# A change to a kernel

A Trainium2 kernel in raw Bass. Each change is traced through the code before it is run; then its result is given, and at the end why.

## The inputs

From the reference program:

~~~python
D_MODEL = 1024
BATCH = 1
SEQ = 1024
DEPTH = 1
DEC_BATCH = 8
DEC_SEQ = 16
PAST_LEN = 512
CHUNK = 64
PLE_DIM = 256
EPS = 1e-6
N_BRANCH = 3
SC_WIDTH = D_MODEL
SC_KERNEL = 3
SSM_INNER = 2 * D_MODEL
SSM_HEAD_DIM = 64
SSM_HEADS = SSM_INNER // SSM_HEAD_DIM
SSM_GROUPS = 4
SSM_STATE = 128
SSM_CONV = 4
SSM_CONV_DIM = SSM_INNER + 2 * SSM_GROUPS * SSM_STATE
CF_WIDTH = D_MODEL
CF_KERNEL = 31
FF_DIM = 2816
FF_KERNEL = 3
OFF_SC = N_BRANCH * D_MODEL
OFF_Z = OFF_SC + 3 * SC_WIDTH
OFF_XBC = OFF_Z + SSM_INNER
OFF_DT = OFF_XBC + SSM_CONV_DIM
OFF_CF = OFF_DT + SSM_HEADS
N_IN = OFF_CF + 2 * CF_WIDTH
kernel_name = "hybrid_streaming_encoder_step"
~~~

The reference program's inputs, by name, type and shape:

~~~text
x_prompt: float32 [1, 1024, 1024]
x_sample: float32 [8, 16, 1024]
p_prompt: float32 [1, 1, 1024, 256]
p_sample: float32 [1, 8, 16, 256]
state_short_conv: float32 [1, 8, 2, 1024]
state_ssm_conv: float32 [1, 8, 3, 3072]
state_ssm: float32 [1, 8, 32, 64, 128]
state_cf_conv: float32 [1, 8, 30, 1024]
state_ffn_conv: float32 [1, 8, 2, 5632]
g_mix: float32 [1, 1024]
w_in: float32 [1, 1024, 13344]
sc_conv_w: float32 [1, 3, 1024]
w_sc_out: float32 [1, 1024, 1024]
ssm_conv_w: float32 [1, 4, 3072]
ssm_conv_b: float32 [1, 3072]
ssm_dt_bias: float32 [1, 32]
ssm_a_log: float32 [1, 32]
ssm_d: float32 [1, 32]
ssm_norm_g: float32 [1, 2048]
w_ssm_out: float32 [1, 2048, 1024]
cf_conv_w: float32 [1, 31, 1024]
cf_conv_b: float32 [1, 1024]
cf_ln_g: float32 [1, 1024]
cf_ln_b: float32 [1, 1024]
w_cf_out: float32 [1, 1024, 1024]
w_o: float32 [1, 1024, 1024]
g_ffn: float32 [1, 1024]
w_up: float32 [1, 1024, 5632]
ff_conv_w: float32 [1, 3, 5632]
ff_conv_b: float32 [1, 5632]
w_down: float32 [1, 2816, 1024]
g_ple: float32 [1, 1024]
w_ple_gate: float32 [1, 1024, 1024]
w_ple_proj: float32 [1, 256, 1024]
g_final: float32 [1024]
~~~

## The kernel

This version passes the check below. Parts that the changes do not touch are left out, as marked.

~~~python
from contextlib import ExitStack, contextmanager
import concourse.bass as bass
from concourse import mybir
F32 = mybir.dt.float32
F32R = mybir.dt.float32r
ALU = mybir.AluOpType
ACT = mybir.ActivationFunctionType
ds = bass.ds
P = 128
D = 1024
TP = 1024
NS, TS = 8, 16
T = TP + NS * TS
NB, BW = 3, T // 3
KD = D // P
HEADS, HD, GROUPS, NST = 32, 64, 4, 128
HG = HEADS // GROUPS
INNER = HEADS * HD
XBC = INNER + 2 * GROUPS * NST
# ... lines 20 to 23 left out
OFF_SC = 3 * D
OFF_Z = OFF_SC + 3 * D
OFF_XBC = OFF_Z + INNER
# ... lines 27 to 31 left out
CK = 31
CPAD = CK - 1
CSEG = CPAD + TS
CFW = CPAD + TP + NS * CSEG
FF_PARTS = (8, 8, 6)
TB_STATE, TB_TAPS, TB_LNG, TB_LNB, TB_GFFN, TB_GPLE, TB_NORM, TB_PROMPT = 0, 16, 19, 20, 21, 22, 23, 25
# ... lines 38 to 44 stand in the diff
    "once_in": (("small_in", 80), ("vs_store", 16), ("out_ssm_p", 16), ("vs_in", 16), ("gf_in", 16)),
    "states_out": (("cf_new_out", 576), ("conv_new_out", 256), ("ff_new_out", 128)),
    "op_in": (("ya_in", 128), ("yc_in", 128), ("yb1_in", 128), ("yb2_in", 128)),
    "op_rg": (("yb1_rg", 32), ("yb2_rg", 32)),
    "op_norm": (("yc_norm", 8), ("yb1_norm", 8), ("yb2_norm", 8)),
    "op_hi": (("ya_hi", 8), ("yc_hi", 8), ("yb1_hi", 8), ("yb2_hi", 8), ("wo_hi", 8)),
    "op_done": (("ya_op", 8), ("yc_op", 8), ("yb1_op", 8), ("yb2_op", 8), ("wo_op", 8)),
}
# ... lines 53 to 65 stand in the diff
    out.append(("gate", 4, "N", [("w_in", 0, 8, 2 * D + t * P, 2 * P) for t in range(2)]))
    out.append(("ya", 4, "M", [("w_sc_out", 0, 8, t * P, 2 * P) for t in range(2)]))
    out.append(("yc", 2, "N", [("w_cf_out", 0, 8, t * P, 4 * P) for t in range(4)]))
    out.append(("yb1", 2, "M", [("w_ssm_out", 0, 8, t * P, 4 * P) for t in range(4)]))
    out.append(("yb2", 4, "N", [("w_ssm_out", 8, 8, t * P, 2 * P) for t in range(2)]))
    out.append(("wo", 4, "M", [("w_o", 0, 8, t * P, 2 * P) for t in range(2)]))
    first = 0
# ... lines 73 to 81 left out
        for step, adds in steps:
# ... lines 83 to 86 left out
def past(name):
    return shared(name)[1]
class Done:
# ... lines 90 to 94 left out
    def wait(self, but=0):
        v = self.n - but
        self.eng.wait_ge(self.sem, v if self.i is None else self.i * self.per + v)
    def do(self, ins):
        self.mark(ins)
        self.wait()
    @contextmanager
    def loop(self, n, per):
        first = self.n
        with self.eng.Fori(0, n) as i:
            self.i, self.per = i, per
            yield i
            assert self.n - first == per, f"{self.n - first} instructions in an iteration"
        self.i, self.n = None, first + n * per
def cols(t, base, n):
    return t[:, ds(base, n)]
def seqs(t, base, pad, shift=0, n=TS):
    seg = pad + TS
    return cols(t, base + pad + TP, NS * seg).rearrange("p (s n) -> p s n", s=NS)[:, :, pad - shift:pad - shift + n]
def tile3(ap):
    return ap.rearrange("p (b n) -> p b n", b=NB)
def tail(ap):
    return ap.rearrange("p (s n) -> p s n", n=TS)
def build(nc, A, O):
    with ExitStack() as ctx:
        sems = {}
        def S(name):
            if name not in sems:
                sems[name] = ctx.enter_context(nc.semaphore(name))
            return sems[name]
        def step(name):
            return S(shared(name)[0])
        base = (nc.sbuf_base + 63) // 64 * 64
        top = [base]
        def at(name, shape, dt, offset):
            return nc.alloc_sbuf_tensor_at(name, shape, dt, offset=offset)
# ... lines 131 to 137 left out
        m_hi, m_at = take("m_hi", KD * T, F32R)
# ... lines 139 to 143 left out
        t_sc, _ = take("t_sc", KD * 32)
        t_xbc, _ = take("t_xbc", XBC // P * 32)
        t_ff, _ = take("t_ff", 2 * FK * 32)
        wide, wide_at = take("wide", 4 * PADW)
# ... lines 148 to 155 left out
        rows = [row0, row1]
        def wcol(k):
            return k * PADW
# ... lines 159 to 165 stand in the diff
        assert KD * CFW * 4 + 9216 + 4 * 4608 <= KD * T * 8
        x_tok = at("x_tok", [P, 9 * D], F32, m_at)
        xn_tok = [at(f"xn_tok{b}", [P, D], F32, m_at + 4096 * (9 + b)) for b in range(2)]
        xt_out = [at(f"xt_out{b}", [P, D], F32, m_at + 54784 + 4096 * b) for b in range(2)]
        g_row = at("g_row", [P, D], F32, m_at + 54784 + 4096 * 2)
# ... lines 171 to 190 left out
        after = [small(f"after{m}", P) for m in range(2)]
# ... lines 192 to 220 left out
        def pieces(s, buf, at_, pad):
            two = PS[:, 3 * s:3 * s + 2, 0:BW]
            return [(two, cols(buf, at_ + pad, 2 * BW).rearrange("p (b n) -> p b n", b=2)),
                    (PS[:, 3 * s + 2, 0:TP - 2 * BW], cols(buf, at_ + pad + 2 * BW, TP - 2 * BW)),
                    (PS[:, 3 * s + 2, TP - 2 * BW:BW].rearrange("p (s n) -> p s n", n=TS), seqs(buf, at_, pad))]
        def scratch(name, rows_, n=T):
            return nc.dram_tensor(name, (rows_, n), F32, kind="Internal").ap()
# ... lines 228 to 234 stand in the diff
        rg_d = scratch("rg_d", (GROUPS + 1) * P)
        gate_d = scratch("gate_d", 3 * D)
        acc_d = scratch("acc_d", D)
        h_d = scratch("h_d", D)
        def chunk(t, j):
            return t[ds(j * P, P), :]
# ... lines 241 to 247 left out
        def first(name):
            return phases[name][3]
# ... lines 250 to 255 left out
        ps_free = [S("ps_free0"), S("ps_free1")]
        def wait_tile(eng, q):
            eng.wait_ge(tile_done, q + 2)
# ... lines 259 to 261 left out
        def wait_freed(eng, name, t, i):
            s, b, per = freed(name, t)
            eng.wait_ge(ps_free[s], i * per + b)
        def free(name, t):
            return ps_free[(first(name) + t) % 2]
# ... lines 267 to 290 left out
        cf_new = at("cf_new", [P, 2304], F32, row0_at)
# ... lines 292 to 295 left out
        def _(sp):
# ... lines 297 to 305 left out
            sp.wait_ge(step("stage_zero"), past("stage_zero") + 2)
# ... lines 307 to 323 left out
            def after_loads(name):
                if name == "xbc0":
                    sp.wait_ge(step("cf_new"), past("cf_new") + 2)
                if name[:3] == "xbc" and name != "xbc3":
                    z = int(name[3])
                    for b in range(3 * z, min(3 * z + 3, NS)):
                        dst = O["cf_s"][0, b].rearrange("r (j q c) -> r j q c", q=4, c=32)
                        for qd in range(4):
                            src = cf_new[32 * qd:32 * qd + CPAD, 0:2048].rearrange("r (j s c) -> r j s c", j=KD, s=NS)
                            sp.dma_start(dst[:, :, qd, :], src[:, :, b, :]).then_inc(step("cf_new_out"), 16)
                if name == "xbc2":
                    save_rows("cf_new_out", cf_new[:, 2048:2304], KD, 0, O["cf_p"][0, 0])
                if name == "side0":
                    sp.wait_ge(step("conv_new"), past("conv_new") + 2)
                    save_rows("conv_new_out", conv_new[:, 0:768], 24, TC_STATE, O["xbc_s"][0].rearrange("s r c -> (s r) c"))
                    save_rows("conv_new_out", conv_new[:, 0:768], 24, TC_PROMPT, O["xbc_p"][0, 0])
                    save_rows("conv_new_out", conv_new[:, 768:1024], KD, TB_STATE, O["sc_s"][0].rearrange("s r c -> (s r) c"))
                    save_rows("conv_new_out", conv_new[:, 768:1024], KD, TB_PROMPT, O["sc_p"][0, 0])
                if name == "dn2":
                    sp.wait_ge(step("ff_new"), past("ff_new") + 1)
                    save_rows("ff_new_out", ff_new, 2 * FK, TF_STATE, O["ff_s"][0].rearrange("s r c -> (s r) c"))
                    save_rows("ff_new_out", ff_new, 2 * FK, TF_PROMPT, O["ff_p"][0, 0])
            for name, (n, operand, body, qb) in phases.items():
                if n == 1:
                    load_w(name, 0, 0)
                    continue
                if name == "xbc":
# ... lines 351 to 357 stand in the diff
                        load_w(name, t, i)
                after_loads(name)
            sp.wait_ge(step("cf_new_out"), past("cf_new_out") + 16 * 36)
# ... lines 361 to 363 left out
        def _(pe):
            pe.sem_inc(tile_done, 1)
            pe.sem_inc(S("y_ps"), 2)
# ... lines 367 to 374 left out
            def tile(name, t, i):
# ... lines 376 to 382 left out
                pe.wait_ge(ps_free[fs], i * per + fb - 1)
# ... lines 384 to 393 left out
            def side_unit(name, t, i, u):
                _, _, body, qb = phases[name]
                s = slot(name, t)
                if u == 0:
                    pe.wait_ge(w_lo_done, i * 2 + qb + t + 3)
                    fs, fb, per = freed(name, 1 - t)
                    pe.wait_ge(ps_free[fs], i * per + fb - (per if t == 0 else 0))
# ... lines 401 to 417 left out
            pe.wait_ge(step("ident_done"), past("ident_done") + 1)
# ... lines 419 to 575 left out
            def wrow(m):
                return wide[:, wcol(m):wcol(m) + T]
# ... lines 578 to 610 left out
            pe.wait_ge(S("fin_done"), 9)
# ... lines 612 to 620 left out
        def _(act):
            own = Done(act, S("act_own"))
            for s in range(2):
                act.sem_inc(ps_free[s], 1)
            for name in ("v_store", "xbc_store0", "xbc_store1", "yin_store0", "yin_store1", "gate_store0",
                         "gate_store1", "ys_store", "side_store", "rg_store", "y_store0", "y_store1", "acc_store0", "acc_store1", "h_store0", "h_store1"):
                act.sem_inc(S(name), 16)
# ... lines 628 to 633 left out
            def store(name, dst, src):
                act.dma_start(dst, src).then_inc(S(name), 16)
# ... lines 636 to 643 left out
            for z, (lo, hi) in enumerate(X_LOADS):
                src = A["x_sample"].rearrange("s t d -> (s t) d").unsqueeze(1) if lo == 8 else \
                    A["x_prompt"][0][lo * P:hi * P, :].rearrange("(c p) d -> p c d", p=P)
                act.dma_start(x_tok[:, lo * D:hi * D].rearrange("p (c d) -> p c d", d=D), src).then_inc(S(f"x_in{z}"), 16)
# ... lines 648 to 650 left out
            act.wait_ge(step("eps_done"), past("eps_done") + 1)
# ... lines 652 to 675 left out
            act.wait_ge(S("n_ready"), 9)
            with act.Fori(0, 8) as i:
                split_after("cf", 0, i)
# ... lines 679 to 716 stand in the diff
            wait_freed(act, "dt", 0, 0)
            act.wait_ge(step("cf_new_out"), past("cf_new_out") + 16 * 36)
            own.do(act.activation(row0[0:HEADS, :], dt_t[0:HEADS, :], ACT.Abs))
            own.do(act.activation(row0[0:HEADS, :], row0[0:HEADS, :], ACT.Exp, scale=-1.0))
# ... lines 721 to 735 stand in the diff
                    elif t % 3 == 1:
# ... lines 737 to 744 stand in the diff
                            .then_inc(S("sc_tap"), 1)
                    else:
# ... lines 747 to 758 stand in the diff
            act.wait_ge(step("ssd_region"), past("ssd_region") + 1)
            def load_block(c, b):
                src = xbc_d.rearrange("(k p) n -> p k n", p=P)[:, :, ds(c * P, P)]
# ... lines 762 to 764 left out
            def side_out(name, t, i, u):
# ... lines 766 to 768 left out
                else:
                    wait_tile(act, i * 2 + t + first(name))
                if u == 0:
                    act.wait_ge(S("side_store"), i * 32 + 16 * (chunks + t + 1))
                act.activation(side_row[:, u * BW:(u + 1) * BW], PS[:, SIDE_BANK, 0:BW], ACT.Copy)\
                    .then_inc(free(name, t) if u == 2 else S("side_out"), 1)
# ... lines 775 to 785 left out
            def exp_rows(k, par):
                act.wait_ge(S("cum_ps"), k + 1)
                act.wait_ge(S("y_ps"), k + 1)
                act.activation(ec[par][:, :], flat(2 * par, 2), ACT.Exp).then_inc(S("e_done"), 1)
            def exp_diffs(k, par):
                act.wait_ge(S("diff_done"), k + 1)
                act.activation(lm[par][:, :], lm[par][:, :], ACT.Exp).then_inc(S("l_done"), 1)
            load_block(0, 0)
            with act.Fori(0, 4) as i:
                for b in range(2):
                    c = i * 2 + b
                    act.wait_ge(S("blk_done"), c + 1)
                    act.wait_ge(S("y_done"), c * 4 + 1)
# ... lines 799 to 806 left out
                    for g in range(GROUPS):
                        act.wait_ge(S("y_done"), c * 4 + g + 2)
# ... lines 809 to 830 left out
            for g in range(GROUPS):
# ... lines 832 to 854 left out
                act.wait_ge(S("y_done"), 34 + g)
# ... lines 856 to 871 left out
            def wrow(m):
                return wide[:, wcol(m):wcol(m) + T]
# ... lines 874 to 877 left out
            with act.Fori(0, 4) as i:
                for t in range(4):
# ... lines 880 to 882 left out
                    act.dma_start(row0[:, :], chunk(y_d, j)).then_inc(S("y_in"), 16)
# ... lines 884 to 889 left out
                    act.activation(tile3(row1[:, :]), pset(slot("z", t)), ACT.Silu).then_inc(free("z", t), 1)
# ... lines 891 to 896 left out
            stat(wrow(3), 4, rstd=False)
            stat(wrow(1), 5, scale=GROUP_SCALE)
            group_rstd(4)
            with act.Fori(0, 4) as i:
# ... lines 901 to 907 stand in the diff
                    act.activation(cols(m_hi, k * T, T), wrow(0), ACT.Copy).then_inc(step("ya_hi"), 1)
                    act.wait_ge(S("v_cent"), k + 1)
                    act.activation(wrow(2), wrow(2), ACT.Square).then_inc(S("v_sq"), 1)
                    split_after("gate", t, i)
                    act.wait_ge(S(f"gate_store{t}"), i * 16 + 16)
                    act.activation(tile3(rows[t][:, :]), pset(slot("gate", t)), ACT.Copy).then_inc(free("gate", t), 1)
# ... lines 914 to 924 left out
            for b, name, nxt, op in ((0, "ya", "yc", "ya_op"), (2, "yc", "yb1", "yc_op"),
# ... lines 926 to 931 left out
                with act.Fori(0, phases[name][0]) as i:
                    for t in range(ln):
# ... lines 934 to 939 left out
                        act.dma_start(gate_row, chunk(gate_d, k + 8 * b)).then_inc(S(f"gate_in{t % 2}"), 16)
                        if name != "ya":
# ... lines 942 to 948 stand in the diff
                            act.dma_start(cols(wide, wcol(2), T), chunk(ys_d, k + 8 * half)).then_inc(step(f"{nxt}_in"), 16)
                            if t == 0:
                                act.dma_start(cols(wide, wcol(1), T), chunk(rg_d, i + 2 * half + 1)).then_inc(step(f"{nxt}_rg"), 16)
                        act.wait_ge(S(f"gate_in{t % 2}"), i * (8 * ln) + 16 * (t // 2 + done // 2 + 1))
                        act.activation(gate_row, gate_row, ACT.Sigmoid).then_inc(S("gate_sig"), 1)
                        if name == "ya":
                            act.wait_ge(step("yc_norm"), past("yc_norm") + k + 1)
                            act.activation(cols(wide, wcol(2), T), cols(wide, wcol(2), T), ACT.Silu,
                                           scale=t_sc[:, ds(k * 32 + TB_LNG, 1)],
                                           bias=t_sc[:, ds(k * 32 + TB_LNB, 1)]).then_inc(S("yc_silu"), 1)
                            act.wait_ge(S("yc_silu"), k + 1)
                            act.activation(cols(n_hi, k * T, T), cols(wide, wcol(2), T), ACT.Copy).then_inc(step("yc_hi"), 1)
                        elif name in ("yc", "yb1"):
                            act.wait_ge(step(f"{nxt}_norm"), past(f"{nxt}_norm") + k + 1)
                            hi = m_hi if name == "yc" else n_hi
                            act.activation(cols(hi, k * T, T), cols(wide, wcol(2), T), ACT.Copy).then_inc(step(f"{nxt}_hi"), 1)
                        split_after(name, t, i)
                        act.wait_ge(S("acc_done"), k + done + 1)
                        if name == "yb2":
                            act.activation(cols(m_hi, k * T, T), acc_row, ACT.Copy).then_inc(step("wo_hi"), 1)
# ... lines 969 to 973 left out
            def residual(name, src_d, squares=None):
                with act.Fori(0, 4) as i:
                    for t in range(2):
                        k = i * 2 + t
                        act.wait_ge(S(f"h_store{t}"), i * 16 + 16 * (n_res[0] // 2 + 1))
                        act.dma_start(rows[t][:, :], chunk(src_d, k)).then_inc(S(f"res_in{t}"), 16)
# ... lines 980 to 986 left out
            def norm(n_before):
# ... lines 988 to 990 left out
                for k in range(KD):
# ... lines 992 to 994 left out
                    act.dma_start(rows[k % 2][:, :], chunk(h_d, k)).then_inc(S(f"np_in{k % 2}"), 16)
# ... lines 996 to 998 left out
            def norm_hi(m):
                k = m % KD
                act.wait_ge(S("np_scaled"), m + 1)
                act.activation(n_hi[:, k * T:(k + 1) * T], cols(wide, wcol(2 + k % 2), T), ACT.Copy).then_inc(S("np_hi"), 1)
# ... lines 1003 to 1005 left out
            for p, n in enumerate(FF_PARTS):
                with act.Fori(0, n) as i:
                    for t in range(2):
                        if t == 1:
                            act.wait_ge(S("ff_conv"), i * 2 + 2 * f0 + 3)
                            act.activation(cols(wide, wcol(2), T), cols(wide, wcol(2), T), ACT.Silu).then_inc(S("ff_silu"), 1)
# ... lines 1012 to 1015 left out
                        act.wait_ge(S("ff_op"), i + f0 + 1)
                        c0 = (f0 + t * FK) * 32
                        act.activation(tile3(wide[:, wcol(2 + t):wcol(2 + t) + T]), pset(slot(f"up{p}", t)), ACT.Identity,
                                       scale=t_ff[:, ds(i * 32 + c0 + TF_TAPS + 2, 1)],
                                       bias=t_ff[:, ds(i * 32 + c0 + TF_BIAS, 1)]).then_inc(free(f"up{p}", t), 1)
# ... lines 1021 to 1034 left out
            def ple(i, last):
                act.wait_ge(S("fin_done"), i + 1)
                act.dma_start(row0[:, :], chunk(h_d, i)).then_inc(S("hf_in"), 16)
                if last:
                    wait_tile(act, i * 2 + first("ple"))
                else:
                    split_after("ple", 0, i)
                act.activation(tile3(row1[:, :]), pset(slot("ple", 0)), ACT.Sigmoid).then_inc(free("ple", 0), 1)
# ... lines 1043 to 1059 left out
        def _(pool):
            own = Done(pool, S("pool_own"))
            pool.sem_inc(w_lo_done, 2)
            for name in ("xbc_state", "sc_state", "ff_state"):
                pool.sem_inc(S(name), 2)
            pool.sem_inc(S("cf_summed"), 1)
# ... lines 1066 to 1072 left out
            def at_register():
                pool.sem_inc(S("pool_waits"), 1)
            pool.memset(cf_stage[:, :], 0.0).then_inc(step("stage_zero"), 1)
            pool.memset(wide[:, 0:2688], 0.0).then_inc(step("stage_zero"), 1)
            pool.memset(eps[:, :], EPS).then_inc(step("eps_done"), 1)
            own.do(pool.memset(ident[:, :], 0.0))
            pool.affine_select(out=ident[:, :], in_=ident[:, :], compare_op=ALU.not_equal, fill=1.0, base=0,
                               pattern=[[-1, P]], channel_multiplier=1).then_inc(step("ident_done"), 1)
            pool.memset(ones[:, :], 1.0 / D).then_inc(step("ones_done"), 1)
# ... lines 1082 to 1086 left out
            pool.memset(v_in[:, :].rearrange("p (j n) -> p j n", j=KD)[:, :, 0:CPAD], 0.0).then_inc(step("v_pads"), 1)
            pool.memset(v_sum[:, :], 0.0).then_inc(step("vs_zero"), 1)
            pool.wait_ge(step("cf_state"), past("cf_state") + 1)
            with own.loop(8, 3) as i:
# ... lines 1091 to 1094 left out
                own.do(pool.tensor_copy(seqs(v_in, i * CFW, CPAD, CPAD, CPAD), old))
                pool.wait_ge(ps_free[1], i + 2)
                at_register()
                own.mark(pool.tensor_copy(old, seqs(v_in, i * CFW, CPAD, CPAD - TS, CPAD)))
                own.mark(pool.tensor_copy(cols(s_cfp, i * 32, CPAD), cols(v_in, i * CFW + TP, CPAD)))
# ... lines 1100 to 1113 stand in the diff
                    at_register()
                    own.mark(pool.tensor_copy(seqs(wide, wcol(t % 2), PAD, 3, 3), rows_))
                    own.wait()
                    pool.sem_inc(S("xbc_pads"), 1)
                    wait_freed(pool, "xbc", t, i)
                    at_register()
# ... lines 1120 to 1132 stand in the diff
                        pool.wait_ge(step("dt_done"), past("dt_done") + 2)
                        pool.wait_ge(S("sc_conv"), j + 1)
                        at_register()
                        own.do(pool.tensor_copy(seqs(wide, wcol(h), PAD, 2, 2), rows_))
                        pool.sem_inc(S("sc_pads"), 1)
                        wait_freed(pool, "sc", t, i)
                        at_register()
# ... lines 1140 to 1147 stand in the diff
                own.do(pool.memset(tri[m][:, :], 1.0))
                own.do(pool.memset(after[m][:, :], 1.0))
                own.do(pool.affine_select(out=tri[m][:, :], in_=tri[m][:, :], compare_op=ALU.is_ge, fill=0.0, base=0,
# ... lines 1151 to 1165 left out
            pool.sem_inc(step("ssd_consts"), 7)
# ... lines 1167 to 1198 left out
            pool.wait_ge(S("y_done"), 37)
# ... lines 1200 to 1214 left out
            with pool.Fori(0, 4) as i:
                for t in range(2):
# ... lines 1217 to 1221 left out
                    pool.tensor_tensor(var, var, wide[:, wcol(2):wcol(2) + T], ALU.add).then_inc(S("var_sum"), 1)
# ... lines 1223 to 1226 left out
            def squares(name, before):
                pool.memset(cols(wide, 0, T), 0.0).then_inc(S("sq_sum"), 1)
# ... lines 1229 to 1239 left out
            for m in range(2):
                pool.memset(wide[:, wcol(m):wcol(m) + PAD], 0.0).then_inc(step("pads2"), 1)
            f0 = 0
            for p, n in enumerate(FF_PARTS):
                with own.loop(n, 4) as i:
                    for t in range(2):
# ... lines 1246 to 1251 left out
                        pool.sem_inc(S("ff_pads"), 1)
# ... lines 1253 to 1255 left out
                        pool.tensor_copy(cols(t_ff, i * 32 + (f0 + t * FK) * 32 + TF_PROMPT, 2),
                                         wide[:, wcol(t) + PAD + TP - 2:wcol(t) + PAD + TP]).then_inc(S("ff_state"), 1)
# ... lines 1258 to 1262 left out
                else:
                    pool.wait_ge(S("ff_op"), FK + 1)
# ... lines 1265 to 1268 left out
            lo_next("ple", 0, 7)
        @block.vector
        def _(v):
# ... lines 1272 to 1278 stand in the diff
                for w, shift in taps:
                    scalar = w_col(w)
                    out.append((acc[0], cols(buf, at_ + pad - shift, TP), scalar))
                    out.append((acc[1], seqs(buf, at_, pad, shift), scalar))
                return out
            def add_taps(ops, sem_=None, goes_on=False):
                for n_, (acc, src, scalar) in enumerate(ops):
                    if n_ >= 2 or goes_on:
                        own.wait(but=1)
                    ins = v.scalar_tensor_tensor(out=acc, in0=src, scalar=scalar, in1=acc, op0=ALU.mult, op1=ALU.add)
                    if sem_ is not None and n_ == len(ops) - 1:
                        ins.then_inc(S(sem_), 1)
                    else:
                        own.mark(ins)
# ... lines 1293 to 1313 left out
            v.sem_inc(step("cf_state"), 1)
            v.wait_ge(step("v_pads"), past("v_pads") + 1)
            with v.Fori(0, 8) as i:
                wait_tile(v, 2 * i + 1)
                v.wait_ge(ps_free[0], i + 2)
# ... lines 1319 to 1322 left out
                ins.then_inc(ps_free[1], 1)
# ... lines 1324 to 1326 left out
            own.mark(v.transpose(t_sc[:, :], wide[:, stage_sc:stage_sc + 256]))
            own.do(v.transpose(t_ff[:, :], wide[:, stage_ff:stage_ff + 2 * FK * 32]))
            v.sem_inc(step("tables"), 1)
# ... lines 1330 to 1353 stand in the diff
            own.do(v.tensor_scalar(row1[h_, :], row0[h_, :], 1.0, None, ALU.add))
            v.sem_inc(step("dt_one_plus"), 1)
            v.wait_ge(S("xbc_state"), 26)
# ... lines 1357 to 1362 left out
            own.do(v.scalar_tensor_tensor(out=da_t[h_, :], in0=d_, scalar=0.0, in1=da_t[h_, :],
                                          op0=ALU.is_equal, op1=ALU.add))
            own.do(v.tensor_tensor(da_t[h_, :], da_t[h_, :], r_, ALU.mult))
            v.scalar_tensor_tensor(out=dt_t[h_, :], in0=dt_t[h_, :], scalar=0.0, in1=da_t[h_, :],
# ... lines 1367 to 1378 stand in the diff
                              rows[h][:, TP:T].rearrange("p (s n) -> p s n", n=TS)]
                        for (src, dst), x in zip(pieces(slot("sc", t), wide, wcol(h), PAD), c_):
                            ins = v.tensor_tensor(dst, src, x, ALU.mult)
                        ins.then_inc(free("sc", t), 1)
                    if t % 3 == 2:
                        v.wait_ge(S("sc_tap"), j + 1)
# ... lines 1385 to 1396 stand in the diff
            v.sem_inc(step("conv_new"), 2)
# ... lines 1398 to 1404 stand in the diff
            def by_head(x, n=HEADS):
                return x.rearrange("p (h n) -> p h n", h=n)
            def ssd_block_head(c):
                v.tensor_copy(da_cur[:, :], da_tok[:, ds(c * HEADS, HEADS)]).then_inc(S("da_cur_done"), 1)
# ... lines 1409 to 1428 left out
            def y_tokens(g, blk, bank):
# ... lines 1430 to 1434 left out
                ins.then_inc(S("y_done"), 1)
            v.wait_ge(step("ssd_consts"), past("ssd_consts") + 7)
            v.wait_ge(step("small_in"), past("small_in") + 80)
            with own.loop(4, 8) as i:
                for b in range(2):
# ... lines 1440 to 1448 left out
                    def new_state(g):
                        k = c * 4 + g
                        v.wait_ge(S("ea_last_done"), k + 1)
                        if g == 0:
                            v.wait_ge(S("h_done"), 4 * c + 1)
# ... lines 1454 to 1457 left out
                        v.tensor_tensor(st, st, PS[:, 7, :], ALU.add).then_inc(S("h_done"), 1)
# ... lines 1459 to 1475 left out
                    v.wait_ge(S("h_done"), 4 * c + 5)
                    v.sem_inc(S("blk_done"), 1)
            v.sem_inc(S("ea_last_done"), 4)
# ... lines 1479 to 1504 left out
            def wrow(m):
                return wide[:, wcol(m):wcol(m) + T]
# ... lines 1507 to 1524 left out
                    v.wait_ge(S("v_in_sem"), k * 16 + 16)
# ... lines 1526 to 1530 left out
            for name, nxt in (("ya", "yc"), ("yc", "yb1"), ("yb1", "yb2"), ("yb2", "wo")):
                n, _, body, _ = phases[name]
                ln = len(body)
                with own.loop(n, ln if name == "ya" else 0) as i:
                    for t in range(ln):
# ... lines 1536 to 1552 left out
                        else:
                            gate_row, acc = (row0[:, :], row1[:, :]) if t % 2 == 0 else (wrow(3), wrow(0))
# ... lines 1555 to 1598 left out
            for p, n in enumerate(FF_PARTS):
                with own.loop(n, 6) as i:
                    for t in range(2):
# ... lines 1602 to 1605 left out
                        taps = [(TF_TAPS + 2 - s_, s_) for s_ in range(1, 3)]
# ... lines 1607 to 1632 left out
                v.tensor_tensor(cols(h_fin, i * T, T), row0[:, :], row1[:, :], ALU.add).then_inc(S("fin_done"), 1)
# ... lines 1634 to 1660 left out
~~~

## The check

Each version is built for the chip and then run in the instruction-level simulator with its race detector on. The run must end, and the outputs must be finite and agree with the reference within bounds. A version can fail by a data race, a semaphore race, a deadlock, NaN or inf, wrong values, a read of memory that it has not written, or a refusal by the build. The simulator fills memory that was never written with NaN and refuses most reads of bytes that still belong to an earlier tile.

## Change 1, to the kernel above

~~~diff
--- before.py
+++ after.py
@@ -38,7 +38,7 @@
 TC_STATE, TC_TAPS, TC_BIAS, TC_PROMPT = 0, 24, 28, 29
 TF_STATE, TF_TAPS, TF_BIAS, TF_PROMPT = 0, 16, 19, 20
 STEPS = {
-    "pool_steps": (("stage_zero", 2), ("eps_done", 1), ("ident_done", 1), ("ones_done", 1), ("v_pads", 1), ("vs_zero", 1), ("pads1", 2), ("ssd_consts", 7), ("pads2", 2)),
+    "pool_steps": (("stage_zero", 2), ("eps_done", 1), ("ident_done", 1), ("ones_done", 1), ("v_pads", 1), ("vs_zero", 1), ("acc_zero", 1), ("pads1", 2), ("ssd_consts", 7), ("pads2", 2)),
     "dve_steps": (("cf_state", 1), ("tables", 1), ("cf_new", 2), ("dt_one_plus", 1), ("dt_done", 2), ("conv_new", 2), ("ssd_region", 1), ("rstd_done", 5), ("ff_new", 1)),
     "pe_steps": (("dt_tok_ps", 1), ("hout_ps", 1), ("ea_ps", 1)),
     "act_steps": (("dt_exp", 1), ("dt_log", 1), ("hout_done", 1), ("ea_done", 1)),
@@ -53,13 +53,13 @@
 def gemm_phases():
     out = []
     out.append(("cf", 8, "N", [("w_in", 0, 8, OFF_CF + D, P), ("w_in", 0, 8, OFF_CF, P)]))
-    out.append(("xbc", 4, "N", [("w_in", 0, 8, OFF_XBC + t * P, 6 * P) for t in range(6)]))
+    out.append(("xbc", 2, "N", [("w_in", 0, 8, OFF_XBC + t * P, 12 * P) for t in range(12)]))
     out.append(("dt", 1, "N", [("w_in", 0, 8, OFF_DT, 0)]))
     sc = []
-    for h in range(2):
+    for h in range(4):
         for part in (1, 2, 0):
-            sc.append(("w_in", 0, 8, OFF_SC + part * D + h * P, 2 * P))
-    out.append(("sc", 4, "N", sc))
+            sc.append(("w_in", 0, 8, OFF_SC + part * D + h * P, 4 * P))
+    out.append(("sc", 2, "N", sc))
     for half in range(2):
         out.append((f"side{half}", 4, "N", [("w_in", 0, 8, half * D + t * P, 2 * P) for t in range(2)]))
     out.append(("z", 4, "N", [("w_in", 0, 8, OFF_Z + t * P, 4 * P) for t in range(4)]))
@@ -159,7 +159,7 @@
         v_in = at("v_in", [P, KD * CFW], F32, m_at)
         s_cf = at("s_cf", [P, KD * NS * 32], F32, m_at + KD * CFW * 4)
         s_cfp = at("s_cfp", [P, KD * 32], F32, m_at + KD * CFW * 4 + 8192)
-        v_acc = at("v_acc", [P, T], F32, m_at + KD * CFW * 4 + 9216)
+        v_acc = [at(f"v_acc{b}", [P, T], F32, m_at + KD * CFW * 4 + (9216, 0)[b]) for b in range(2)]
         v_sum = at("v_sum", [P, T], F32, m_at + KD * CFW * 4 + 9216 + 4608)
         dt_t = at("dt_t", [P, T], F32, m_at + KD * CFW * 4 + 9216 + 2 * 4608)
         da_t = at("da_t", [P, T], F32, m_at + KD * CFW * 4 + 9216 + 3 * 4608)
@@ -228,7 +228,7 @@
         xt_d = scratch("xt_d", D)
         xbc_d = scratch("xbc_d", XBC)
         yin_d = scratch("yin_d", D)
-        v_d = scratch("v_d", D)
+        v_d = scratch("v_d", P + D)
         vs_d = scratch("vs_d", P)
         y_d = scratch("y_d", INNER)
         ys_d = scratch("ys_d", INNER)
@@ -351,7 +351,8 @@
                     for z in range(n):
                         for t in range(len(body)):
                             load_w(name, t, z)
-                        after_loads(f"xbc{z}")
+                            if t % 6 == 5:
+                                after_loads(f"xbc{2 * z + t // 6}")
                     continue
                 with sp.Fori(1 if name == "cf" else 0, n) as i:
                     for t in range(len(body)):
@@ -679,38 +680,40 @@
                 act.wait_ge(ps_free[1], i + 1)
                 act.activation(tile3(row0[:, :]), pset(0), ACT.Sigmoid).then_inc(ps_free[0], 1)
                 split_after("cf", 1, i)
-            def cf_tap(c):
+            def cf_tap(c, par):
                 act.wait_ge(S("v_store"), c * 16 + 16)
                 act.wait_ge(S("cf_summed"), c + 1)
                 w = t_cf[:, ds(c * 32 + CK - 1, 1)]
                 bias = t_cf[:, ds(c * 32 + CK, 1)]
-                act.activation(v_acc[:, 0:TP], cols(v_in, c * CFW + CPAD, TP), ACT.Identity, bias=bias, scale=w)
-                act.activation(tail(v_acc[:, TP:T]), seqs(v_in, c * CFW, CPAD), ACT.Identity, bias=bias, scale=w)\
+                act.activation(v_acc[par][:, 0:TP], cols(v_in, c * CFW + CPAD, TP), ACT.Identity, bias=bias, scale=w)
+                act.activation(tail(v_acc[par][:, TP:T]), seqs(v_in, c * CFW, CPAD), ACT.Identity, bias=bias, scale=w)\
                     .then_inc(S("cf_tap"), 1)
-            def cf_out(c):
+            def cf_out(c, par):
                 act.wait_ge(S("cf_conv"), c + 1)
-                store("v_store", chunk(v_d, c), v_acc[:, :])
-            act.wait_ge(step("tables"), past("tables") + 1)
-            with act.Fori(0, 4) as i:
-                for t in range(6):
-                    j = i * 6 + t
-                    if t == 0:
-                        cf_tap(i)
+                store("v_store", chunk(v_d, c), v_acc[par][:, :])
+            act.wait_ge(step("cf_new"), past("cf_new") + 2)
+            act.wait_ge(step("acc_zero"), past("acc_zero") + 1)
+            with act.Fori(0, 2) as i:
+                for t in range(12):
+                    j = i * 12 + t
+                    par = t // 6
+                    if t % 6 == 0:
+                        cf_tap(2 * i + par, par)
                     split_after("xbc", t, i)
                     pad, acc = wcol(t % 2), wcol(2 + t % 2)
                     act.wait_ge(S("xbc_state"), j + 1)
                     for src, dst in pieces(slot("xbc", t), wide, pad, PAD):
                         act.activation(dst, src, ACT.Copy)
-                    act.wait_ge(S(f"xbc_store{t % 2}"), i * 48 + 16 * (t // 2 + 1))
+                    act.wait_ge(S(f"xbc_store{t % 2}"), i * 96 + 16 * (t // 2 + 1))
                     act.activation(tile3(wide[:, acc:acc + T]), pset(slot("xbc", t)), ACT.Identity,
-                                   scale=t_xbc[:, ds(i * 192 + t * 32 + TC_TAPS + 3, 1)],
-                                   bias=t_xbc[:, ds(i * 192 + t * 32 + TC_BIAS, 1)]).then_inc(free("xbc", t), 1)
+                                   scale=t_xbc[:, ds(i * 384 + t * 32 + TC_TAPS + 3, 1)],
+                                   bias=t_xbc[:, ds(i * 384 + t * 32 + TC_BIAS, 1)]).then_inc(free("xbc", t), 1)
                     act.wait_ge(S("xbc_conv"), j + 3)
                     act.activation(wide[:, acc:acc + T], wide[:, acc:acc + T], ACT.Silu).then_inc(S("xbc_silu"), 1)
                     act.wait_ge(S("xbc_silu"), j + 1)
                     store(f"xbc_store{t % 2}", chunk(xbc_d, j), wide[:, acc:acc + T])
-                    if t == 5:
-                        cf_out(i)
+                    if t % 6 == 2:
+                        cf_out(2 * i + par, 1 - par)
             split_after("dt", 0, 0)
             x_ = tile3(dt_t[0:HEADS, :])
             act.activation(x_, pset(slot("dt", 0), HEADS), ACT.Identity, bias=dtb[0:HEADS, :]).then_inc(free("dt", 0), 1)
@@ -721,15 +724,17 @@
             act.activation(a_neg[0:HEADS, :], a_neg[0:HEADS, :], ACT.Exp).then_inc(step("dt_exp"), 1)
             act.wait_ge(step("dt_one_plus"), past("dt_one_plus") + 1)
             act.activation(da_t[0:HEADS, :], row1[0:HEADS, :], ACT.Ln).then_inc(step("dt_log"), 1)
-            with act.Fori(0, 4) as i:
-                for t in range(6):
-                    h = t // 3
-                    if t == 0:
-                        cf_tap(i + 4)
+            with act.Fori(0, 2) as i:
+                for t in range(12):
+                    par = t // 6
+                    h4 = t // 3
+                    h = h4 % 2
+                    if t % 6 == 0:
+                        cf_tap(2 * i + 4 + par, par)
                     if t % 3 == 0:
                         split_after("sc", t, i)
                         s_, b_, per_ = freed("sc", t + 1)
-                        act.wait_ge(ps_free[s_], i * per_ + b_ - per_)
+                        act.wait_ge(ps_free[s_], i * per_ + b_ - 3)
                         if t == 0:
                             act.wait_ge(step("dt_done"), past("dt_done") + 2)
                         act.activation(tile3(rows[h][:, :]), pset(slot("sc", t)), ACT.Copy).then_inc(free("sc", t), 1)
@@ -737,8 +742,8 @@
                         split_after("sc", t, i)
                         wait_freed(act, "sc", t, i)
                         acc = wcol(2 + h)
-                        act.wait_ge(S(f"yin_store{h}"), i * 16 + 16)
-                        w = t_sc[:, ds(i * 64 + h * 32 + TB_TAPS + 2, 1)]
+                        act.wait_ge(S(f"yin_store{h}"), i * 32 + 16 * (h4 // 2 + 1))
+                        w = t_sc[:, ds(i * 128 + h4 * 32 + TB_TAPS + 2, 1)]
                         act.activation(wide[:, acc:acc + TP], wide[:, wcol(h) + PAD:wcol(h) + PAD + TP],
                                        ACT.Identity, scale=w)
                         act.activation(tail(wide[:, acc + TP:acc + T]), seqs(wide, wcol(h), PAD), ACT.Identity, scale=w)\
@@ -747,12 +752,13 @@
                         split_after("sc", t, i)
                         wait_freed(act, "sc", t, i)
                         acc = wcol(2 + h)
-                        store(f"yin_store{h}", chunk(yin_d, i * 2 + h), wide[:, acc:acc + T])
-                        if t == 5:
-                            cf_out(i + 4)
-            act.wait_ge(S("cf_summed"), 9)
+                        store(f"yin_store{h}", chunk(yin_d, i * 4 + h4), wide[:, acc:acc + T])
+                    if t % 6 == 2:
+                        cf_out(2 * i + 4 + par, 1 - par)
+            cf_out(8, 1)
+            act.wait_ge(S("cf_summed"), 10)
             act.dma_start(vs_d[:, :], v_sum[:, :]).then_inc(step("vs_store"), 16)
-            act.wait_ge(S("v_store"), 16 * 9)
+            act.wait_ge(S("v_store"), 16 * 10)
             act.wait_ge(S("xbc_store0"), 16 * 13)
             act.wait_ge(S("xbc_store1"), 16 * 13)
             act.wait_ge(step("vs_store"), past("vs_store") + 16)
@@ -901,7 +907,7 @@
                 for t in range(2):
                     k = i * 2 + t
                     act.wait_ge(S("var_sum"), k + 1)
-                    act.dma_start(wrow(2), chunk(v_d, k)).then_inc(S("v_in_sem"), 16)
+                    act.dma_start(wrow(2), chunk(v_d, k + 1)).then_inc(S("v_in_sem"), 16)
                     act.wait_ge(step("ya_op"), past("ya_op") + k + 1)
                     act.dma_start(wrow(0), chunk(yin_d, k)).then_inc(step("ya_in"), 16)
                     act.wait_ge(step("ya_in"), past("ya_in") + k * 16 + 16)
@@ -942,7 +948,7 @@
                             act.dma_start(acc_row, chunk(acc_d, k)).then_inc(S(f"acc_in{t % 2}"), 16)
                         if name == "ya":
                             act.wait_ge(step("yc_op"), past("yc_op") + k + 1)
-                            act.dma_start(cols(wide, wcol(2), T), chunk(v_d, k)).then_inc(step("yc_in"), 16)
+                            act.dma_start(cols(wide, wcol(2), T), chunk(v_d, k + 1)).then_inc(step("yc_in"), 16)
                         elif name in ("yc", "yb1"):
                             half = 0 if name == "yc" else 1
                             act.wait_ge(step(f"{nxt}_op"), past(f"{nxt}_op") + k + 1)
@@ -1100,14 +1106,18 @@
             own.wait()
             pool.sem_inc(S("cf_saved"), 1)
             pool.wait_ge(step("tables"), past("tables") + 1)
+            pool.wait_ge(step("cf_new"), past("cf_new") + 2)
+            pool.memset(v_acc[1][:, :], 0.0).then_inc(step("acc_zero"), 1)
             for m in range(2):
                 pool.memset(wide[:, wcol(m):wcol(m) + PAD], 0.0).then_inc(step("pads1"), 1)
-            def sum_cf(c):
+            def sum_cf(c, par):
                 pool.wait_ge(S("cf_conv"), c + 1)
-                pool.tensor_tensor(v_sum[:, :], v_sum[:, :], v_acc[:, :], ALU.add).then_inc(S("cf_summed"), 1)
-            with own.loop(4, 12) as i:
-                for t in range(6):
-                    j = i * 6 + t
+                pool.wait_ge(step("acc_zero"), past("acc_zero") + 1)
+                pool.wait_ge(S("cf_summed"), c + 1)
+                pool.tensor_tensor(v_sum[:, :], v_sum[:, :], v_acc[par][:, :], ALU.add).then_inc(S("cf_summed"), 1)
+            with own.loop(2, 24) as i:
+                for t in range(12):
+                    j = i * 12 + t
                     lo_next("xbc", t, i)
                     rows_ = cols(t_xbc, j * 32 + TC_STATE, 24).rearrange("p (s n) -> p s n", s=NS)
                     pool.wait_ge(S("xbc_conv"), j + 1)
@@ -1120,13 +1130,13 @@
                     own.mark(pool.tensor_copy(rows_, seqs(wide, wcol(t % 2), PAD, PAD - TS, 3)))
                     pool.tensor_copy(cols(t_xbc, j * 32 + TC_PROMPT, 3), wide[:, wcol(t % 2) + TP:wcol(t % 2) + TP + 3])\
                         .then_inc(S("xbc_state"), 1)
-                    if t == 5:
-                        sum_cf(i)
+                    if t % 6 == 2:
+                        sum_cf(2 * i + t // 6, 1 - t // 6)
             lo_next("dt", 0, 0)
-            with own.loop(4, 4) as i:
-                for t in range(6):
-                    h = t // 3
-                    j = i * 2 + h
+            with own.loop(2, 8) as i:
+                for t in range(12):
+                    h = t // 3 % 2
+                    j = i * 4 + t // 3
                     lo_next("sc", t, i)
                     if t % 3 == 1:
                         rows_ = cols(t_sc, j * 32 + TB_STATE, 16).rearrange("p (s n) -> p s n", s=NS)
@@ -1140,8 +1150,9 @@
                         own.mark(pool.tensor_copy(rows_, seqs(wide, wcol(h), PAD, 2 - TS, 2)))
                         pool.tensor_copy(cols(t_sc, j * 32 + TB_PROMPT, 2), wide[:, wcol(h) + PAD + TP - 2:wcol(h) + PAD + TP])\
                             .then_inc(S("sc_state"), 1)
-                    if t == 5:
-                        sum_cf(i + 4)
+                    if t % 6 == 2:
+                        sum_cf(2 * i + 4 + t // 6, 1 - t // 6)
+            sum_cf(8, 1)
             for h in range(2):
                 pool.wait_ge(S(f"yin_store{h}"), 16 * 5)
             for m in range(2):
@@ -1272,7 +1283,7 @@
             own = Done(v, S("dve_own"))
             for name in ("xbc_conv", "sc_conv", "ff_conv", "stat_out"):
                 v.sem_inc(S(name), 2)
-            for name in ("op_done", "ff_op", "fin_done", "y_done", "h_done"):
+            for name in ("cf_conv", "op_done", "ff_op", "fin_done", "y_done", "h_done"):
                 v.sem_inc(S(name), 1)
             def older_taps(buf, at_, pad, acc, taps, w_col):
                 out = []
@@ -1330,24 +1341,24 @@
             v.wait_ge(S("cf_saved"), 1)
             v.transpose(cf_new[:, 0:2048], s_cf[:, :]).then_inc(step("cf_new"), 1)
             v.transpose(cf_new[:, 2048:2304], s_cfp[:, :]).then_inc(step("cf_new"), 1)
-            def cf_taps(c, t):
+            def cf_taps(c, t, par):
                 if t == 0:
                     v.wait_ge(S("cf_tap"), c + 1)
                 taps = [(CPAD - s_, s_) for s_ in range(5 * t + 1, 5 * t + 6)]
-                add_taps(older_taps(v_in, c * CFW, CPAD, (v_acc[:, 0:TP], tail(v_acc[:, TP:T])), taps,
+                add_taps(older_taps(v_in, c * CFW, CPAD, (v_acc[par][:, 0:TP], tail(v_acc[par][:, TP:T])), taps,
                                     lambda w: t_cf[:, ds(c * 32 + w, 1)]), "cf_conv" if t == 5 else None, goes_on=t > 0)
             def acc_row(m):
                 return wide[:, wcol(m):wcol(m) + TP], tail(wide[:, wcol(m) + TP:wcol(m) + T])
             v.wait_ge(step("pads1"), past("pads1") + 2)
-            with own.loop(4, 89) as i:
-                for t in range(6):
-                    j = i * 6 + t
+            with own.loop(2, 178) as i:
+                for t in range(12):
+                    j = i * 12 + t
                     wait_freed(v, "xbc", t, i)
                     v.wait_ge(S("xbc_pads"), j + 1)
                     taps = [(TC_TAPS + 3 - s_, s_) for s_ in range(1, 4)]
                     add_taps(older_taps(wide, wcol(t % 2), PAD, acc_row(2 + t % 2), taps,
-                                        lambda w: t_xbc[:, ds(i * 192 + t * 32 + w, 1)]), "xbc_conv")
-                    cf_taps(i, t)
+                                        lambda w: t_xbc[:, ds(i * 384 + t * 32 + w, 1)]), "xbc_conv")
+                    cf_taps(2 * i + t // 6, t % 6, t // 6)
             v.wait_ge(step("dt_exp"), past("dt_exp") + 1)
             h_ = slice(0, HEADS)
             own.mark(v.tensor_scalar(a_neg[h_, :], a_neg[h_, :], -1.0, None, ALU.mult))
@@ -1367,12 +1378,12 @@
                                    op0=ALU.max, op1=ALU.add).then_inc(step("dt_done"), 1)
             v.wait_ge(step("dt_done"), past("dt_done") + 1)
             v.tensor_scalar(da_t[h_, :], dt_t[h_, :], a_neg[h_, 0:1], None, ALU.mult).then_inc(step("dt_done"), 1)
-            with own.loop(4, 65) as i:
-                for t in range(6):
-                    h = t // 3
-                    j = i * 2 + h
+            with own.loop(2, 130) as i:
+                for t in range(12):
+                    h = t // 3 % 2
+                    j = i * 4 + t // 3
                     if t % 3 == 1:
-                        wait_tile(v, i * 6 + t + first("sc"))
+                        wait_tile(v, i * 12 + t + first("sc"))
                         wait_freed(v, "sc", t - 1, i)
                         v.wait_ge(S("sc_state"), j + 1)
                         c_ = [rows[h][:, 0:2 * BW].rearrange("p (b n) -> p b n", b=2), rows[h][:, 2 * BW:TP],
@@ -1385,12 +1396,12 @@
                         v.wait_ge(S("sc_pads"), j + 1)
                         taps = [(TB_TAPS + 2 - s_, s_) for s_ in range(1, 3)]
                         add_taps(older_taps(wide, wcol(h), PAD, acc_row(2 + h), taps,
-                                            lambda w: t_sc[:, ds(i * 64 + h * 32 + w, 1)]), "sc_conv")
-                        wait_tile(v, i * 6 + t + first("sc"))
+                                            lambda w: t_sc[:, ds(i * 128 + t // 3 * 32 + w, 1)]), "sc_conv")
+                        wait_tile(v, i * 12 + t + first("sc"))
                         v.wait_ge(S("sc_conv"), j + 3)
                         acc = tile3(wide[:, wcol(2 + h):wcol(2 + h) + T])
                         v.tensor_tensor(acc, acc, pset(slot("sc", t)), ALU.mult).then_inc(free("sc", t), 1)
-                    cf_taps(i + 4, t)
+                    cf_taps(2 * i + 4 + t // 6, t % 6, t // 6)
             v.wait_ge(S("sc_state"), 10)
             own.mark(v.transpose(conv_new[:, 0:768], t_xbc[:, :]))
             own.do(v.transpose(conv_new[:, 768:1024], t_sc[:, :]))
@@ -1398,7 +1409,7 @@
             v.wait_ge(step("dt_tok_ps"), past("dt_tok_ps") + 1)
             own.mark(v.tensor_copy(dt_tok[:, :], PS[:, 0, 0:9 * HEADS]))
             own.mark(v.tensor_copy(da_tok[:, :], PS[:, 1, 0:9 * HEADS]))
-            v.wait_ge(S("cf_summed"), 9)
+            v.wait_ge(S("cf_summed"), 10)
             own.do(v.memset(h_t[:, :], 0.0))
             v.sem_inc(step("ssd_region"), 1)
             v.sem_inc(S("blk_done"), 1)
~~~

### Trace

1. Hunks in order.
 - STEPS: `acc_zero` (1) added to `pool_steps` between `vs_zero` and `pads1`.
 - gemm_phases: xbc becomes 2 trips of 12 tiles, sc 2 trips of 12.
 - v_acc becomes two buffers, at +9216 and at +0 after v_in (s_cf's bytes).
 - v_d grows by P rows.
 - SP: after_loads at t%6==5.
 - ACT: cf_tap/cf_out by parity, stores delayed, waits on cf_new and acc_zero, counts rescaled, final `cf_out(8, 1)`, v_store and cf_summed counts 10.
 - ACT: v_d is read at k+1.
 - Pool: memset of v_acc[1], sum_cf delayed, loops rescaled.
 - DVE: cf_conv starts at 1, loops rescaled, cf_summed 10.

2. Weight order. Old xbc trip i, tile t: column OFF_XBC + t*P + i*6P, so block 6i+t. New: t*P + i*12P, block 12i+t. The same 24 blocks in order. sc: old h in 2, stride 2P: block 2i+h; new 4i+h4. Same. The tile total is unchanged at 24 each, so `first()` of later phases is unchanged, and parity by t also holds because 12 and 6 are both even.

3. v_acc[1] spans KD*CFW*4 + 0..4608 after m_at (T=1152, 4608 bytes). s_cf is 8192 bytes there. s_cf's last reader is `v.transpose(cf_new[:, 0:2048], s_cf[:, :])`, which increments cf_new. Pool waits `past("cf_new") + 2` before the memset, so the overwrite follows the read. s_cfp at +8192 is not touched. v_acc[0] at 9216..13824, v_sum at 13824: no overlap.

4. Does Pool's wait on cf_new form a cycle? DVE's cf_new follows `v.wait_ge(S("cf_saved"), 1)`, which Pool increments just before in program order. `tables` is earlier. DVE then waits pads1, which Pool gives after the memset. No cycle.

5. `past` for pool_steps: the shared semaphore sums preceding steps. acc_zero's increment comes after v_pads and vs_zero in Pool program order and before pads1, matching the table. The two vs_zero/acc_zero users: ACT waits past+1, sum_cf waits past+1. Could a wait be met by a different increment? Pool's memsets complete in queue order as in the existing chain, and each is one increment of the same engine.

6. cf_conv counts. DVE starts at 1; tap c's final op adds 1, so after chunk c cf_conv = c+2. cf_out(c) waits c+1, meaning chunk c-1 is done, and stores buffer 1-par at chunk(v_d, c). So row block c holds value of chunk c-1: block 0 gets the zero buffer, block k+1 gets chunk k. Readers use `chunk(v_d, k + 1)`. v_d has P + D rows, nine blocks. Buffer: chunk c uses c%2: in xbc c = 2i+par, in sc c = 2i+4+par, parity par. cf_out(c,1-par) stores buffer of chunk c-1. For c=0: par 0, buffer 1 zeros. For c=8: buffer of chunk 7 = 1; `cf_out(8, 1)` matches.

7. cf_tap(c) overwrites v_acc[par], last holding chunk c-2, stored in cf_out(c-1) and summed in sum_cf(c-1). Wait v_store >= c*16+16. Initial 16; cf_out(n) raises to 16*(n+2). cf_tap(c) needs cf_out(c-1) done: 16*(c+1) = c*16+16. It holds. cf_summed initial 1; sum_cf(n) raises to n+2; cf_tap(c) needs sum_cf(c-1): c+1. Holds. One v_store semaphore has at most one DMA in flight? cf_out(c) is issued at t%6==2 after cf_tap(c), which waited for every earlier store. For c=8: cf_out(7) may be in flight when cf_out(8) is issued; only the final 16*10 wait follows, total 16*(1+9)=160. All nine, so it is full. No partial meaning arises from a mid wait then.

8. cf_tap(0): does buffer 0 have readers before? cf_summed 1 and v_store 16 start satisfied. sum_cf(0) adds buffer 1's zeros; `acc_zero` awaited. v_sum read-modify-write ordered by `S("cf_summed"), c + 1`. First: initial cf_summed 1 satisfies c=0; v_sum's memset (vs_zero) is earlier on the shared semaphore than acc_zero. Good.

9. cf_tap(1) on ACT at t=6 overwrites buffer 1 = zeros, needs cf_out(0) store done and sum_cf(0). Both waited. DVE reads chunk c taps after cf_tap semaphore c+1; cf_tap increments once per chunk. DVE's cf_taps(c+1,0) starts buffer 1-par while cf_out(c+1) reads par buffer: read of chunk c's buffer only, no DVE write until chunk c+2's tap. DVE's own order: add_taps at t=0 has `goes_on=t > 0`, so n_<2 skips the own wait, and the wait but=1 orders the rest on alternating accumulators. At t=0 the accumulator was written by ACT, awaited.

10. Question: the sum at `t % 6 == 2` on Pool waits cf_conv c+1 (chunk c-1's final op), which DVE issues at t%6==5 of the previous group. ACT at t%6==2 waits the same. DVE at t=5 of the earlier group needs xbc_pads and the freed tile of that group, which Pool and ACT produced before in program order. Next, DVE at t=6 waits cf_tap(c), from ACT at t=6, needing sum_cf(c-1) at Pool's t=2 of the previous group. No cycle.

11. own.loop counts. Pool xbc: 12 per 6 tiles → 24 per 12 (2 each). Pool sc: old 4 per two middles, so 8. sum_cf uses no mark. DVE xbc: per tile taps 3*2-1=5, cf 5*2=10 with the last tile 9: 5*6+59=89; times two 178. sc: 59+2*3=65; doubled 130. All agree. The two cf_conv completions per 12 skip marks consistently. In the t=6 case, own.wait(but=1) for n_>=2 uses marks of that group.

12. At t=5's last op carries cf_conv, not own. For the xbc group, the last of xbc taps also goes unmarked; the following cf_taps with goes_on waits but=1, which covers n-1 marks. Next op's accumulator pair: preceding marks are cf's from tile t-1, then five xbc marks, so the two previous cf ops are older than but=1. Closed. At t=5 in xbc, the cf final seqs op n_=9 waits likewise.

13. Indices. t_xbc: i*384+t*32 = (12i+t)*32. t_sc: i*128+h4*32. xbc_store: per trip 6 stores per parity, 96; t//2+1 offset: t=0, i=0 → 16 initial. Old 48 per 3. Final 16*13 holds. yin_store h: two per trip, i*32+16*(h4//2+1): i=0,h4=2 → 32, after the first store. Good; total 16*5. yin chunk i*4+h4.

14. `act.wait_ge(ps_free[s_], i * per_ + b_ - 3)` replaces minus per_. Tile t+1 in sc is of odd/even slot; freed gives the count reached once that tile itself is freed. Old per_: 6 tiles over two slots, one free each → 3 per slot per trip. So the old constant was 3, and new per_ is 6; the old offset of 3 is kept. This wait concerns rows[h], and formerly the same h row's use one trip (6 tiles) earlier, freed at slot of t+1 three counts ago. At t=6, h=0, tile 7: minus 3 covers tile 1's free by DVE, the reader of rows[0]. `wait_freed` for tile q in slot requires tile q free through b_; for i=0,t=0 it refers to before sc, as before. Good.

15. sc slot hazards: ACT at t%3==1 waits `wait_freed(act,"sc",t,i)`; DVE `wait_freed(v, "sc", t - 1, i)`; all use the phase per. `side_unit` and `fs/fb/per` at `fb - (per if t == 0 else 0)` concern side phases only, unchanged. `wait_tile(v, i * 12 + t + first("sc"))` matches.

16. SP: old after_loads(f"xbc{z}") for z 0..3 after 6 loads; new 2z+t//6 gives 0..3 at the same positions. cf_new waits there unchanged. The load_w inner lines are left out, but take name, t, z from phases.

17. ACT waits cf_new instead of tables; DVE raises tables before cf_new on the same engine's shared semaphore, so it is implied. cf_new shares storage with row0 (`row0_at`); ACT still waits cf_new_out before using row0. cf_new waits for cf_saved by Pool, which needs cf loop ends; ACT's earlier parts supply these. No cycle.

18. End: ACT waits cf_summed 10 (1+9) and v_store 160; Pool's `sum_cf(8, 1)` gives the tenth, cf_conv reaching 9 = 8+1. vs_store DMA reads v_sum after. DVE's h_t memset waits 10, so Pool no longer reads v_acc. ACT's store of v_acc[1] is ordered before `ssd_region` consumers by ACT's own wait, but DVE does not wait v_store. The old DVE waited only `cf_summed` 9 as well, with the last store read possibly live; then h_t's bytes matter. The h_t address is left out; the preceding wait dt_tok_ps comes from PE, whose lines are also left out. `ssd_region` is asserted only after h_t.

19. Forecast: counts, parities and block shifts all close. The riskiest new access is the reuse of s_cf's bytes by v_acc[1], closed by Pool's `pool.wait_ge(step("cf_new"), past("cf_new") + 2)`; the residual doubt is h_t's placement in step 18 and the hidden load lines. A pass is expected.

Verdict before the run: it passes the check (chance of passing: 77 in 100).

### Result

The version failed with a data race.

~~~text
RaceCondition: Single-core race (core 0)
WRITE(wide_63) without proper synchronization with prior op READ(wide_63) that updates xbc_store0 to 208, but this WRITE only waited on xbc_store0 >= 192. The prior op is SDMA packets on HWDGE queue of Activation (qActDynamicHW) engines 0,1,2,3,4,5,6,7,8,9,10,11,12,13,14,15 (#44 on engine 0).
Prior Instruction I-8637 : ACT DMACopy out=[dt.float32@xbc_d_set:R[Activation_tmp_8635][[1152, 128], [1, 1152]], R64[Activation_bcreg1_lo:Activation_bcreg1_hi]] in=[dt.float32@wide_63_set+2362:[[4724, 128], [1, 1152]], R64[Activation_bcreg1_lo:Activation_bcreg1_hi]] queue=qActDynamicHW mode=Copy oob_is_err=True cce_op=AluOpType.bypass single_packet=False ant_dge_precooked=True  update:S[xbc_store0]+=16
Current Instruction I-8776 : ACT Activation out=[dt.float32@wide_63_set+2362:[[4724, 128], [1, 1024]]] in=[dt.float32@wide_63_set+3:[[4724, 128], [1, 1024]], 0, dt.float32@t_sc_60_set:R[Activation_tmp_8774][[256, 128], [1, 1]], 0] func=ActivationFunctionType.Identity 
~~~

## Trying a fix

Each xbc_store counter starts at 16 and takes twelve stores, ending at 208. The earlier op is ACT's xbc store of t=10, i=1 from wcol(2). Its acc was guarded by 96+16*6=192. The later op is the sc tap writing `wide[:, acc:acc + TP]` at t=1, h=0, which waits only for yin_store0. Before the change `cf_out(3)` followed the last xbc stores on the same queue, so `cf_tap(4)`'s v_store wait of 80 also covered their reads by ring order. Moving it to `if t % 6 == 2:` puts it at t=8, ahead of the stores of t=10 and t=11. The tap must wait for the full counts. xbc_store1 has the same gap at h=1, wcol(3). Waiting for both before the sc loop covers both rows and keeps the delayed v stores; the existing 16 * 13 waits come after that loop.

~~~diff
--- before.py
+++ after.py
@@ -725,4 +725,6 @@
             act.wait_ge(step("dt_one_plus"), past("dt_one_plus") + 1)
             act.activation(da_t[0:HEADS, :], row1[0:HEADS, :], ACT.Ln).then_inc(step("dt_log"), 1)
+            act.wait_ge(S("xbc_store0"), 16 * 13)
+            act.wait_ge(S("xbc_store1"), 16 * 13)
             with act.Fori(0, 2) as i:
                 for t in range(12):
~~~

ACT issued all 24 xbc stores before these waits, so 208 is reachable on both counters without any later instruction, and no cycle arises. DVE writes those rows only after sc_tap. The last yin stores precede `cf_out(8, 1)` and Pool awaits 16 * 5. No count or space changes. The remaining risk is a later hidden race, chiefly h_t or another left-out tile lying over v_acc[1] while its last store reads. Chance of passing: 77 in 100.

The patched version failed with a data race.

~~~text
RaceCondition: Single-core race (core 0)
WRITE(h_t_93) without proper synchronization with prior op READ(v_acc1_76) that updates v_store to 160, but this WRITE only waited on v_store >= 144. The prior op is SDMA packets on HWDGE queue of Activation (qActDynamicHW) engines 0,1,2,3,4,5,6,7,8,9,10,11,12,13,14,15 (#58 on engine 0).
Prior Instruction I-8987 : ACT DMACopy wait:S[cf_conv]>=9 out=[dt.float32@v_d_set+1179648:[[1152, 128], [1, 1152]]] in=[dt.float32@v_acc1_76_set:[[1152, 128], [1, 1152]]] queue=qActDynamicHW mode=Copy oob_is_err=True cce_op=AluOpType.bypass single_packet=False ant_dge_precooked=True  update:S[v_store]+=16
Current Instruction I-16275 : DVE Memset wait:S[cf_summed]>=10 out=[dt.float32@h_t_93_set:[[2048, 128], [1, 2048]]] mode=Const constant=0  update:S[dve_own]++1
~~~

### A second try, on top of the first

The first cause held: the xbc_store0 race is gone, and a second one that it hid now shows. The earlier op is ACT's `cf_out(8, 1)`, which waits for cf_conv 9 and reads v_acc1, raising v_store from 16+16*8=144 to 160. The later op is DVE's `own.do(v.memset(h_t[:, :], 0.0))`, which waits for cf_summed 10. That counts Pool's sum and says nothing of the store's read. This is the doubt of step 18: the change put `v_acc[1]` in s_cf's bytes, free since cf_new, and h_t lies over them. Only ACT waits for 16 * 10. DVE must wait for 160 before the memset; the wait also precedes ssd_region and everything gated by it. Moving v_acc1 would need addresses that are left out.

~~~diff
--- before.py
+++ after.py
@@ -1413,4 +1413,5 @@
             own.mark(v.tensor_copy(da_tok[:, :], PS[:, 1, 0:9 * HEADS]))
             v.wait_ge(S("cf_summed"), 10)
+            v.wait_ge(S("v_store"), 16 * 10)
             own.do(v.memset(h_t[:, :], 0.0))
             v.sem_inc(step("ssd_region"), 1)
~~~

160 counts the initial 16 and all nine stores, so the last read of v_acc1 is over before h_t is written. ACT issues `cf_out(8, 1)` after DVE's last cf_conv increment, which precedes the new wait in DVE's order, so no cycle is seen. No count or space changes. What remains is a Pool constant or other left-out tile over v_acc1 that is written without waiting for ssd_region. Chance of passing: 86 in 100.

The patched version passed the check.

The run confirms that the three added waits together pass the check; the patched version was not run on a chip. The first try's two waits were run without the third and removed the first race. The patch cures both faults. It adds this order: `cf_tap(4)` now waits for the last two xbc stores, and `ssd_region` for the last v store. The first try's "waits only for yin_store0" is loose to the point of false: `split_after` and `wait_freed` stand there too; `yin_store0` is the only store wait printed at the tap.

## Why change 1 failed

The order that the old code relied on came from where `cf_out` stood. The rule, by the Trainium skill's DMA page, is that within one queue of one engine a later descriptor's completion implies that an earlier one has finished reading. In the passing kernel `cf_out(3)` followed both last xbc stores on the same queue, and all of them have 128 partitions on all 16 engines, so the `v_store` wait in `cf_tap(4)` protected both rows.

The second fault has a plainer rule: a DMA on ACT's queue, like this store, may still be reading its source until a wait on its full completion count, or on that of a later DMA over the same rings, shows that it has finished. Another reader's signal does not show it. Before the change s_cf's bytes had no store to wait for; their last reader was DVE's own transpose, which `cf_new` follows.

On a chip the overwrite could corrupt the store's source, since no printed wait orders the pair; the actual timing is not run.

The trace in hindsight. Step 13 is where the first fault was missed: "Final 16*13 holds." The count is right, but the step checked the total and not where that wait stands, which is after the sc loop, while sc writes `wcol(2 + h)`, the same columns that the xbc stores read. No step carried the wide buffers across the phase boundary. Steps 6 and 7 moved the `v_store` arithmetic correctly but took `cf_out` only as the guard of `v_acc`, not also as the store behind the last xbc stores.

Step 18 raised a second doubt, the `h_t` memset against the last v store, and leaned on the old wait. That comparison was unsound: the last chunk's buffer is now `v_acc[1]`, at other bytes. The placement of `h_t` is not printed, but the second run showed that the two overlap and that the doubt was a real race. Step 19 was therefore false in calling the reuse of s_cf's bytes "closed" by Pool's wait on `cf_new`: that wait orders Pool's memset of `v_acc[1]` after the transpose that reads s_cf, and leaves the next writer of the bytes, the `h_t` memset, unordered with the last v store.

To carry over. When a store on a queue is moved earlier, list the earlier-issued DMAs whose reads its semaphore wait was also covering, and check that each buffer's next writer is still ordered after those reads. When a buffer is placed on other bytes, check that the next writer of those bytes is ordered after the buffer's last reads, DMA reads included.
